# A change to a kernel

A Trainium2 kernel in raw Bass. Each change is traced through the code before it is run; then its result is given, and at the end why.

## The inputs

From the reference program:

~~~python
D_MODEL = 1024
BATCH = 1
SEQ = 512
DEPTH = 2
CHUNK = 64
LEFT_CHUNKS = 8
BAND_CHUNKS = LEFT_CHUNKS + 1
BAND_LEN = BAND_CHUNKS * CHUNK
HEAD_DIM = 64
MIX_A_WIDTH = D_MODEL // 2
MIX_B_WIDTH = D_MODEL - MIX_A_WIDTH
A_HEADS = MIX_A_WIDTH // HEAD_DIM
MAX_REL = 2 * CHUNK
SSM_GROUP = 16
SSM_GROUPS = MIX_B_WIDTH // SSM_GROUP
SSM_STATE = 64
DT_MIN = 1e-3
DT_MAX = 1e-1
C_WIDTH = D_MODEL
C_HEADS = C_WIDTH // HEAD_DIM
SB_BLOCK = 128
D_FF = -(-8 * D_MODEL // (3 * 256)) * 256
DEEPNORM_ALPHA = (2 * DEPTH) ** 0.25
DEEPNORM_BETA = (8 * DEPTH) ** -0.25
LN_EPS = 1e-5
N_EVEN = (DEPTH + 1) // 2
N_ODD = DEPTH // 2
EVEN_IN = 3 * MIX_A_WIDTH + MIX_B_WIDTH
ODD_IN = 3 * C_WIDTH
kernel_name = "hybrid_chunkattn_s5_stickbreak_deepnorm"
~~~

The reference program's inputs, by name, type and shape:

~~~text
x: float32 [1, 512, 1024]
even_w_in: float32 [1, 1024, 2048]
even_rel_bias: float32 [1, 8, 257]
ssm_lambda_re: float32 [1, 32, 64]
ssm_lambda_im: float32 [1, 32, 64]
ssm_b_re: float32 [1, 32, 64, 16]
ssm_b_im: float32 [1, 32, 64, 16]
ssm_c_re: float32 [1, 32, 16, 64]
ssm_c_im: float32 [1, 32, 16, 64]
ssm_d: float32 [1, 32, 16]
ssm_log_dt: float32 [1, 32]
ssm_glu_w: float32 [1, 512, 512]
ssm_glu_b: float32 [1, 512]
even_w_out: float32 [1, 1024, 1024]
odd_w_in: float32 [1, 1024, 3072]
odd_w_out: float32 [1, 1024, 1024]
ffn_w1: float32 [2, 1024, 2816]
ffn_w3: float32 [2, 1024, 2816]
ffn_w2: float32 [2, 2816, 1024]
ln_mix_g: float32 [2, 1024]
ln_mix_b: float32 [2, 1024]
ln_ffn_g: float32 [2, 1024]
ln_ffn_b: float32 [2, 1024]
~~~

## The kernel

This version passes the check below. Parts that the changes do not touch are left out, as marked.

~~~python
import math
from contextlib import ExitStack
import numpy as np
import concourse.bass as bass
from concourse import mybir
P = 128
D = 1024
S = 512
KT = D // P
NT = S // P
DFF = 2816
FT = DFF // P
WA = 512
AT = WA // P
HD = 64
A_HEADS = WA // HD
C_HEADS = D // HD
CHUNK = 64
MAX_REL = 2 * CHUNK
NREL = 2 * MAX_REL + 1
G, GI, PS = 32, 16, 64
PAIRS = G // 2
GQ = G // AT
PQ = PAIRS // AT
L = P // GI
NC = S // L
ALPHA = 4.0 ** 0.25
EPS = 1e-5
QSCALE = HD ** -0.5
MASKED = -1e30
WB = 1024
RAW = 3
WS = 5
TAIL = 4
ALU = mybir.AluOpType
ACT = mybir.ActivationFunctionType
F32 = mybir.dt.float32
F32R = mybir.dt.float32r
AX = mybir.AxisListType
# ... lines 40 to 42 left out
ROUNDER = 1.5 * 2.0 ** 23
PI_BELOW = 3.1415925
HEAD_PAIRS = C_HEADS // 2
PIECE = (((3, 0),), ((2, 0), (0, 384)), ((1, 0),))
PIECE_W = (512, 512, 256)
PIECES = 3 * HEAD_PAIRS
def build(nc, x, even_w_in, rel, lam_re, lam_im, b_re, b_im, c_re, c_im, d_skip, log_dt, glu_w, glu_b,
          even_w_out, odd_w_in, odd_w_out, w1, w3, w2, ln_mix_g, ln_mix_b, ln_ffn_g, ln_ffn_b, out):
    blocks = []
    def feature_tile(w, c0):
        blocks.append(w[:, c0:c0 + P].rearrange("(k p) n -> p k n", p=P))
    def row_tiles(w, r0, c0, cols):
        n = WB // cols
        blocks.append(w[r0:r0 + n * P, c0:c0 + cols].rearrange("(k p) n -> p k n", p=P))
# ... lines 57 to 65 left out
    GLU = len(blocks)
    for b in range(2):
        blocks.append(glu_w[0][:, b * 256:(b + 1) * 256].rearrange("(k p) n -> p k n", p=P))
    EOUT = len(blocks)
    for k in range(KT):
        row_tiles(ewo, k * P, 0, D)
    FFN = [len(blocks), 0]
    def ffn_blocks(layer):
        FFN[layer] = len(blocks)
        for m in range(FT):
            feature_tile(w1[layer], m * P)
            feature_tile(w3[layer], m * P)
        for k in range(FT):
            row_tiles(w2[layer], k * P, 0, D)
    ffn_blocks(0)
    OV = len(blocks)
    for k in range(KT):
        row_tiles(owi, k * P, 2 * D, D)
    OQK = len(blocks)
# ... lines 85 to 87 left out
    OOUT = len(blocks)
# ... lines 89 to 91 left out
    NBLK = len(blocks)
    ctx = ExitStack()
    with ctx:
        base = 16512
        fence = ctx.enter_context(nc.sbuf_tensor("fence", [P, (229344 - base) // 4], F32))
        at = [base]
        def put(name, shape, dt=F32, off=None):
            o = at[0] if off is None else off
            t = nc.alloc_sbuf_tensor_at(name, shape, dt, offset=o)
            size = (4 * int(np.prod(shape[1:])) + 31) // 32 * 32
            if off is None:
                at[0] += size
            return t, o + size
        def fixed(name, shape, dt=F32):
            return put(name, shape, dt)[0]
        raw = fixed("raw", [P, RAW, WB])
        whi = fixed("whi", [P, WS, WB], F32R)
# ... lines 109 to 129 left out
        def even(name, shape, dt=F32):
            t, e[0] = put(name, shape, dt, e[0])
            assert e[0] <= arena_end, (name, e[0] - arena_end)
            return t
        pt = even("pt", [P, NT, S])
        bias = even("bias", [P, 2, S])
# ... lines 136 to 194 left out
        ps = ctx.enter_context(nc.psum_tensor("ps", [P, 8, S], F32))
        psf = ps[:].rearrange("p b n -> p (b n)")
        u_dram = nc.dram_tensor("u_scratch", (AT, P, S), F32, kind="Internal").ap()
        y_dram = nc.dram_tensor("y_scratch", (AT, P, S), F32, kind="Internal").ap()
        rel_dram = nc.dram_tensor("rel_scratch", (A_HEADS, 5 * P), F32, kind="Internal").ap()
        def sem(name):
            return ctx.enter_context(nc.semaphore(name))
# ... lines 202 to 230 left out
            sem(n) for n in ("y_gelu", "y_hi", "y_ready", "glu_done", "glu_sig", "ob_ready", "ob_hi", "mix_b"))
        acc_done, var_ready, std_ready, rstd_ready, scaled, h_ready, h_last, lnp_landed, h_landed = (
            sem(n) for n in ("acc_done", "var_ready", "std_ready", "rstd_ready", "scaled", "h_ready", "h_last",
                             "lnp_landed", "h_landed"))
        silu_ready, g_ready, g_hi, g_lo = (sem(n) for n in ("silu_ready", "g_ready", "g_hi", "g_lo"))
        ov_out, qk_hi, qk_out = sem("ov_out"), sem("qk_hi"), sem("qk_out")
        z_done, beta_ready, keep_ready, k_ready, w_ready, wt_done, wt_act, wt_dve, opv_done, o_out, newest_ready = (
            sem(n) for n in ("z_done", "beta_ready", "keep_ready", "k_ready", "w_ready", "wt_done", "wt_act",
                             "wt_dve", "opv_done", "o_out", "newest_ready"))
        omix_hi, omix = sem("omix_hi"), sem("omix")
        early_done, early_added = sem("early_done"), sem("early_added")
        dve_self, act_self = sem("dve_self"), sem("act_self")
        out_stored = sem("out_stored")
        ITEMS = [(hd, i) for hd in range(A_HEADS) for i in range(NT)]
        TICKS = len(ITEMS) + NT - 1
        STEPS = 5
        TOEP = 16 * L * 2
        PERIOD = 7
        SSM_BANK = (7, 5)
        def ssm_steps(n):
            after = [(n // PERIOD - 1, 4)] if n % PERIOD == 0 else []
            now = [(n // PERIOD, n % PERIOD)] if n % PERIOD < 4 else []
            return [(q, st) for q, st in after + now if 0 <= q < AT]
        def ssm_read(q, st):
            k = STEPS * q + st
            return ssm_out[k % 2], k // 2 + 1
        X_USED = 24
        def qk_of(n):
            return n // 4 + 2 if n % 4 == 3 and n // 4 + 2 < 2 * AT else None
        EARLY_K = KT // 2
        MIX_AT = {20: range(EARLY_K), 22: (4, 5), 23: (6,)}
        EARLY_AT = {n: (2 * (n - 21), 2 * (n - 21) + 1) for n in range(21, 25)}
        EARLY = [(t, half) for t in range(NT) for half in range(2)]
        LEAD = 2
        def oqk_runs(n):
            p, r = divmod(n + 1, 3)
            runs = (((2 * p + 2, 0, 5),), ((2 * p + 2, 5, 8), (2 * p + 3, 0, 3)), ((2 * p + 3, 3, 8),))[r]
            return [run for run in runs if run[0] < 2 * KT]
        def oqk_ends(n):
            return [m for m, _, end in oqk_runs(n) if end == KT]
        def piece_cols(t, w):
            return t[:, 0:2 * w].rearrange("p (h x) -> p h x", h=2)
        def z_of(n):
            return ps[:, 2 * (n % 2):2 * (n % 2) + 2, 0:PIECE_W[n % 3]]
        def segments_upto(n):
            return sum(2 * len(PIECE[i % 3]) for i in range(n))
        def turned_out_by(n):
            return (wt_act, n // 3 + 1) if n % 3 == 1 else (wt_dve, n // 3 * 2 + (1 if n % 3 == 0 else 2))
        def qk_bank(n):
            return 7 if n == 1 else 6
        block = ctx.enter_context(nc.Block())
        @block.sync
        def _(sp_):
            eng = nc.sync
            issued = [0]
            def weights_upto(n):
                while issued[0] < min(n, NBLK):
                    b = issued[0]
                    if b >= RAW:
                        sp_.wait_ge(w_lo, b - RAW + 1)
                    src = blocks[b]
                    dst = raw[:, b % RAW, :].rearrange("p (k n) -> p k n", k=src.shape[1])
                    eng.dma_start(dst, src).then_inc(w_landed[b % RAW], 16)
                    issued[0] += 1
            xt = x[0].rearrange("(t p) d -> t p d", p=P)
            eng.dma_start(pl[:, 7, :], lam_re[0].rearrange("(a b) p -> a (b p)", b=2)).then_inc(lam_landed, 16)
            eng.dma_start(pl[:, 8, :], lam_im[0].rearrange("(a b) p -> a (b p)", b=2)).then_inc(lam_landed, 16)
            eng.dma_start(dt2[:], log_dt[0].rearrange("(a b) -> a b", b=2)).then_inc(lam_landed, 16)
            eng.dma_start(h[:, 0, :], xt[0]).then_inc(x_landed[0], 16)
            weights_upto(1)
            for t in range(1, NT):
                eng.dma_start(h[:, t, :], xt[t]).then_inc(x_landed[t], 16)
            weights_upto(2)
            eng.dma_start(bnr[:], b_re[0].rearrange("(a b) p i -> (b p) a i", b=2)).then_inc(b_landed, 16)
            eng.dma_start(bni[:], b_im[0].rearrange("(a b) p i -> (b p) a i", b=2)).then_inc(b_landed, 16)
            for dst, src in ((cdr, c_re), (cdi, c_im)):
                for dup in range(2):
                    eng.dma_start(dst[:, :, dup, :], src[0].rearrange("(t g) j p -> (g j) t p", g=GQ)).then_inc(
                        c_landed, 16)
            eng.dma_start(reltab[:], rel[0]).then_inc(rel_landed, 16)
            for b in range(2):
                eng.dma_start(dd[b * GI:(b + 1) * GI], d_skip[0].rearrange("(a b) j -> b a j", b=2)[b]
                              .partition_broadcast(GI)).then_inc(d_landed, 16)
            eng.dma_start(glub[:], glu_b[0].rearrange("(t p) -> p t", p=P), allow_slow_non_contiguous=True).then_inc(glub_landed, 16)
            weights_upto(5)
            for q in range(AT):
                weights_upto(q + 7)
                sp_.wait_ge(proj_out, q + 1)
                eng.dma_start(u_dram[q], uP[:].rearrange("p s c -> p (s c)")).then_inc(u_stored, 16)
                sp_.wait_ge(u_stored, 16 * (q + 1))
                src = u_dram[q].rearrange("(g i) (s c) -> s i g c", g=GQ, s=L)
                for s in range(L):
                    r = L - 1 - s
                    eng.dma_start(u8[GI * r:GI * (r + 1), q], src[s]).then_inc(u_landed[q], 16)
            def load_bias(hd):
                if hd >= 2:
                    sp_.wait_ge(s_biased, NT * (hd - 1))
                src = bass.AP(rel_dram.tensor, hd * 5 * P, [[1, P], [1, S]])
                eng.dma_start(bias[:, hd % 2, :], src).then_inc(bias_landed[hd % 2], 16)
# ... lines 330 to 357 left out
            for n in range(TICKS):
                if qk_of(n) is not None:
                    weights_upto(2 * AT + qk_of(n) + 7)
                if n % NT == 1 and 0 < n // NT < A_HEADS - 1:
                    load_bias(n // NT + 1)
                ssm_moves(ssm_steps(n))
            def load_norm(n):
                for i, p in enumerate([(ln_mix_g, ln_mix_b), (ln_ffn_g, ln_ffn_b)][n % 2]):
                    eng.dma_start(lnp[:, i, :], p[n // 2].partition_broadcast(P)).then_inc(lnp_landed, 16)
# ... lines 367 to 390 left out
        def _(pool):
# ... lines 392 to 406 left out
            def lower_upto(n):
                while split[0] < min(n, NBLK):
                    b = split[0]
                    pool.wait_ge(w_hi, b + 1)
                    eng.tensor_tensor(wlo[:, b % WS, :], raw[:, b % RAW, :], whi[:, b % WS, :].bitcast(F32),
                                      ALU.subtract).then_inc(w_lo, 1)
                    split[0] += 1
            own = [0]
            def link(ins):
                own[0] += 1
                ins.then_inc(pool_self, 1)
                pool.wait_ge(pool_self, own[0])
            def sum_of_products(o_, a, b, c, d, op, signal, value):
                n = int(np.prod(o_.shape[1:]))
                t0, t1 = (gt[:, k, 0:n].rearrange("p (a b c) -> p a b c", b=o_.shape[2], c=GI) for k in range(2))
                eng.tensor_tensor(t0, a, b, ALU.mult).then_inc(pool_self, 1)
                own[0] += 1
                link(eng.tensor_tensor(t1, c, d, ALU.mult))
                eng.tensor_tensor(o_, t0, t1, op).then_inc(signal, 1)
                pool.wait_ge(signal, value)
            def build_in(q):
                if q:
                    pool.wait_ge(ssm_done, STEPS * (q - 1) + 2)
                pq = slice(q * PQ, (q + 1) * PQ)
                sh = (P, PQ, L, GI)
                b_r = bbr[:, pq].unsqueeze(2).broadcast_to(sh)
                b_i = bbi[:, pq].unsqueeze(2).broadcast_to(sh)
                a_r, a_i = (pw[:, k, pq, 0:L].unsqueeze(3).broadcast_to(sh) for k in range(2))
                sum_of_products(wnr[:], b_r, a_r, b_i, a_i, ALU.subtract, wn_ready, 2 * q + 1)
                sum_of_products(wni[:], b_r, a_i, b_i, a_r, ALU.add, wn_ready, 2 * q + 2)
# ... lines 437 to 457 left out
            for n in range(TICKS):
                if n % PERIOD == 2 and n // PERIOD + 1 < AT:
                    build_in(n // PERIOD + 1)
                if n and n % PERIOD == 0 and n // PERIOD < AT:
                    build_out(n // PERIOD)
                if qk_of(n) is not None:
                    lower_upto(2 * AT + qk_of(n) + 5)
            def norm(n, f):
                lower_upto(f + 1)
                for t in range(NT - 1):
                    if t == NT - 2:
                        lower_upto(f + 2)
                    pool.wait_ge(scaled, (NT - 1) * n + t + 1)
                    if t == 0:
                        pool.wait_ge(lnp_landed, 32 * (n + 1))
                    eng.tensor_tensor(h[:, t, :], h[:, t, :], lnp[:, 1, :], ALU.add).then_inc(h_ready, 1)
# ... lines 474 to 476 left out
            for n in range(PIECES):
                for m in oqk_ends(n):
                    lower_upto(min(OQK + m + WS + 1, OOUT + WS))
            lower_upto(OOUT + WS)
            norm(2, FFN[1])
            norm(3, NBLK)
        @block.scalar
        def _(act):
# ... lines 485 to 487 left out
            def upper_upto(n):
                while rounded[0] <= min(n, NBLK - 1):
                    b = rounded[0]
                    act.wait_ge(w_landed[b % RAW], 16 * (b // RAW + 1))
                    if b >= WS:
                        act.wait_ge(w_used, b - WS + 1)
                    eng.copy(whi[:, b % WS, :], raw[:, b % RAW, :]).then_inc(w_hi, 1)
                    rounded[0] += 1
            def link(ins):
                own[0] += 1
                ins.then_inc(act_self, 1)
                act.wait_ge(act_self, own[0])
            def upper_x(n, t):
                act.wait_ge(turned, NT * n + t + 1)
                eng.copy(xhi[:, :, t * P:(t + 1) * P],
                         psf[:, 2 * t * S:2 * (t + 1) * S].rearrange("p (k n) -> p k n", k=KT)).then_inc(x_hi, 1)
# ... lines 504 to 537 left out
            def ssm_outs(steps):
                for q, s in steps:
                    k = STEPS * q + s
                    bank = ps[:, SSM_BANK[k % 2], :]
                    if s in (0, 1):
                        act.wait_ge(ssm_done, k + 1)
                        eng.copy((winr, wini)[s][:].rearrange("p a n -> p (a n)"), bank).then_inc(ssm_out[k % 2], 1)
                    if s == 4:
                        act.wait_ge(ssm_done, k + 1)
                        if q:
                            act.wait_ge(y_stored, 16 * q)
                        eng.copy(y8[:].rearrange("p g c -> p (g c)"), bank).then_inc(ssm_out[k % 2], 1)
            def qk_out(n):
                if n % 2 == 0:
                    project_out(AT + n, qT[:, n // 2, :].rearrange("p (t n) -> p t n", n=P)[:, :, ::-1], QSCALE)
                else:
                    project_out(AT + n, kT[:, n // 2, :])
# ... lines 555 to 557 left out
            for n in range(2):
                upper_upto(2 * AT + n + 4)
                qk_out(n)
            def softmax_exp(n):
                w = (ITEMS[n][1] + 1) * P
                act.wait_ge(s_negmax, n + 1)
                eng.activation(sc[:, n % 3, 0:w], sc[:, n % 3, 0:w], ACT.Exp, bias=sm[:, n % 3, 1:2],
                               accum_out=sm[:, n % 3, 2:3]).then_inc(s_exp, 1)
            def turned_out(n):
                hd, i = ITEMS[n]
                act.wait_ge(pt_done, n + 1)
                if hd and i == 0:
                    act.wait_ge(pv_done, hd)
                eng.copy(pt[:, 0:i + 1, i * P:(i + 1) * P],
                         ps[:, 2 + n % 2, 0:(i + 1) * P].rearrange("p (j n) -> p j n", n=P)[:, :, ::-1]).then_inc(
                             pt_out, 1)
            def pair_keep(j):
                act.wait_ge(pv_done, 2 * j + 2)
                if j == 0:
                    act.wait_ge(u_stored, 16 * AT)
                    act.wait_ge(bd_ready, 4)
                eng.copy(kept[:, j, :], ps[:, 6, :]).then_inc(ao_kept, 1)
            def pair_upper(j):
                if j < 2:
                    act.wait_ge(ao_kept, j + 1)
                else:
                    act.wait_ge(pv_done, 2 * j + 2)
                act.wait_ge(w_used, GLU)
                eng.copy(xhi[:, j, :], kept[:, j, :] if j < 2 else ps[:, 6, :]).then_inc(ao_hi, 1)
# ... lines 587 to 593 left out
            for n in range(TICKS):
# ... lines 595 to 599 left out
                if qk_of(n) is not None:
                    qk_out(qk_of(n))
                    upper_upto(2 * AT + qk_of(n) + 5)
                if n in (10, 18):
# ... lines 604 to 630 left out
            def norm(n, f):
                def std(t):
                    act.wait_ge(var_ready, NT * n + t + 1)
                    eng.activation(lns[:, t, 1:2], lns[:, t, 0:1], ACT.Sqrt).then_inc(std_ready, 1)
                for t in range(NT - 1):
                    if n < 3 and t == 2:
                        upper_x(n + 1, 0)
                        upper_x(n + 1, 1)
# ... lines 639 to 647 left out
            def product(first, nk):
                for k in range(nk):
                    upper_upto(first + k)
# ... lines 651 to 661 left out
                    eng.copy(ghi[:, m, :], gt[:, m % 2, :]).then_inc(g_hi, 1)
                product(f + 2 * FT, FT)
            product(EOUT, KT)
            upper_upto(FFN[0])
            norm(0, FFN[0])
            ffn(0)
            upper_upto(OV)
            norm(1, OV)
            product(OV, KT)
            upper_upto(OQK + 3)
            act.wait_ge(w_used, OV + KT)
            for t in (3, 0, 1, 2):
                eng.copy(ov[:, t, :], psf[:, 2 * t * S:2 * (t + 1) * S]).then_inc(ov_out, 1)
            def stick_gates(n):
                w = PIECE_W[n % 3]
                act.wait_ge(z_done, n + 1)
                if n >= 2:
                    act.wait_ge(k_ready, segments_upto(n - 1))
                eng.activation(piece_cols(keep[:, n % 2], w), z_of(n), ACT.Sigmoid, scale=-1.0).then_inc(keep_ready, 1)
                if n >= 2:
                    act.wait_ge(w_ready, n - 1)
                eng.activation(piece_cols(beta[:, n % 2], w), z_of(n), ACT.Sigmoid).then_inc(beta_ready, 1)
            def weights_out(n):
                act.wait_ge(wt_done, n + 1)
                act.wait_ge(opv_done, n // 3)
                for i, x0 in PIECE[n % 3]:
                    ins = eng.copy(wT[:, :, 0:i + 1, i * P:(i + 1) * P],
                                   ps[:, 4:6, x0:x0 + (i + 1) * P].rearrange("p h (j x) -> p h j x", x=P))
                ins.then_inc(wt_act, 1)
            def oqk_outs(n):
                act.wait_ge(w_used, OQK + n + 1)
                if n >= 4 and n % 2 == 0:
                    act.wait_ge(z_done, 3 * (n // 2 - 1))
                hi = oqk_hi[:, n // 2 % 2, n % 2, :]
                if n % 2 == 0:
                    eng.mul(hi, ps[:, qk_bank(n), :], QSCALE).then_inc(qk_hi, 1)
                else:
                    eng.copy(hi, ps[:, qk_bank(n), :]).then_inc(qk_hi, 1)
            def pair_out(j):
                act.wait_ge(opv_done, j + 1)
                eng.copy(oatt[:, j, :], ps[:, 7, :]).then_inc(o_out, 1)
            def mix_upper(j):
                act.wait_ge(o_out, j + 1)
                act.wait_ge(w_used, OOUT)
                eng.copy(xhi[:, j, :], oatt[:, j, :]).then_inc(omix_hi, 1)
            for n in range(LEAD):
                upper_upto(OQK + n + 4)
                oqk_outs(n)
            for n in range(-1, PIECES + 1):
                if n + 1 < PIECES:
                    stick_gates(n + 1)
                if n >= 5 and n % 3 == 2:
                    pair_out((n - 5) // 3)
                for m in oqk_ends(n):
                    oqk_outs(m)
                    upper_upto(min(OQK + m + WS, OOUT + WS - 1))
                for j in MIX_AT.get(n, ()):
                    mix_upper(j)
                if n > 0 and (n - 1) % 3 == 1:
                    weights_out(n - 1)
            upper_upto(OOUT + 6)
            pair_out(KT - 1)
            mix_upper(KT - 1)
            upper_upto(OOUT + 7)
            upper_upto(FFN[1])
            norm(2, FFN[1])
            ffn(1)
            norm(3, NBLK)
        @block.vector
        def _(dve):
            eng = nc.vector
            own = [0]
            def count(ins):
                own[0] += 1
                ins.then_inc(dve_self, 1)
            def settle():
                dve.wait_ge(dve_self, own[0])
            def link(ins):
                count(ins)
                settle()
            def tt(o_, a, b, op):
                return eng.tensor_tensor(o_, a, b, op)
            def lower_x(n, t):
                dve.wait_ge(x_hi, NT * n + t + 1)
                cols = slice(t * P, (t + 1) * P)
                tt(xlo[:, :, cols], psf[:, 2 * t * S:2 * (t + 1) * S].rearrange("p (k n) -> p k n", k=KT),
                   xhi[:, :, cols].bitcast(F32), ALU.subtract).then_inc(x_ready, 1)
            def products4(a_r, a_i, b_r, b_i, n, shape):
                v4 = [t[:, 0:n] if len(shape) == 1 else
                      t[:, 0:n].rearrange("p (a b) -> p a b", b=shape[-1]) if len(shape) == 2 else
                      t[:, 0:n].rearrange("p (a b c) -> p a b c", b=shape[-2], c=shape[-1]) for t in t4]
                for o_, (a, b) in zip(v4, ((a_r, b_r), (a_i, b_i), (a_r, b_i), (a_i, b_r))):
                    count(tt(o_, a, b, ALU.mult))
                settle()
                return v4
            def cmul(o_r, o_i, a_r, a_i, b_r, b_i, n, shape):
                v4 = products4(a_r, a_i, b_r, b_i, n, shape)
                count(tt(o_r, v4[0], v4[1], ALU.subtract))
                count(tt(o_i, v4[2], v4[3], ALU.add))
                settle()
            AR, AI, FR, FI, M8, CS, SN, LR, LI, M, MAG, TH, RS, RC, A, B, C_, D_ = range(18)
            dve.wait_ge(lam_landed, 48)
            dve.wait_ge(dt_ready, 1)
            dtb = dt2[:].unsqueeze(2).broadcast_to((PAIRS, 2, PS))
            def q_(i):
                return pl[:, i, :]
            def q2(i):
                return pl[:, i, :].rearrange("a (b p) -> a b p", b=2)
            tt(q2(M), q2(LR), dtb, ALU.mult).then_inc(m_ready, 1)
            link(tt(q2(TH), q2(LI), dtb, ALU.mult))
            link(eng.tensor_scalar(q_(A), q_(TH), 1 / (2 * math.pi), ROUNDER, ALU.mult, ALU.add))
            link(eng.tensor_scalar(q_(A), q_(A), ROUNDER, None, ALU.subtract))
            for part in (TWO_PI_1, TWO_PI_2, TWO_PI_3):
                link(eng.scalar_tensor_tensor(out=q_(TH), in0=q_(A), scalar=-part, in1=q_(TH),
                                              op0=ALU.mult, op1=ALU.add))
            link(eng.tensor_scalar(q_(RS), q_(TH), PI_BELOW, -PI_BELOW, ALU.min, ALU.max))
            link(eng.tensor_scalar(q_(RC), q_(RS), -1.0, None, ALU.mult))
            link(tt(q_(RC), q_(RC), q_(RS), ALU.min))
            eng.tensor_scalar(q_(RC), q_(RC), math.pi / 2, None, ALU.add).then_inc(arg_ready, 1)
            for t in range(NT):
# ... lines 782 to 829 left out
            def wide(i, n):
                return par[:, i, :].unsqueeze(2).broadcast_to((P, PAIRS, n))
            dve.wait_ge(b_landed, 32)
            cmul(bbr[:], bbi[:], bnr[:], bni[:], wide(FR, GI), wide(FI, GI), PAIRS * GI, (PAIRS, GI))
# ... lines 834 to 858 left out
            while n < NC:
# ... lines 860 to 862 left out
                for lo in range(0, n, 16):
                    w = min(n, 16)
                    cmul(phr[:, :, n + lo:n + lo + w], phi[:, :, n + lo:n + lo + w], phr[:, :, lo:lo + w],
                         phi[:, :, lo:lo + w], a[0].unsqueeze(2).broadcast_to((P, PAIRS, w)),
# ... lines 867 to 869 left out
            def rotate(q, part):
# ... lines 871 to 873 left out
                def flat(t):
                    return t[:].rearrange("p a c -> p (a c)")
                if part == 0:
                    count(eng.tensor_copy(decay[:, :, 1:], par[:, M8, pq].unsqueeze(2).broadcast_to((P, PQ, NC - 1))))
# ... lines 878 to 896 left out
            def ssm_vector(n):
                for q, s in ssm_steps(n):
                    k = STEPS * q + s
                    if s == 3:
# ... lines 901 to 906 left out
                        tt(gk[:, :, 0, :], gk[:, :, 0, :], dd[:, q * PQ:(q + 1) * PQ, :],
                           ALU.add).then_inc(gk_ready, 1)
                if n // PERIOD < AT and 2 <= n % PERIOD <= 4:
                    rotate(n // PERIOD, n % PERIOD - 2)
            dve.wait_ge(const_ready, 6)
# ... lines 912 to 924 left out
            def normalised(n):
                w = (ITEMS[n][1] + 1) * P
                dve.wait_ge(s_exp, n + 1)
                link(eng.reciprocal(sm[:, n % 3, 3:4], sm[:, n % 3, 2:3]))
                eng.tensor_scalar(sc[:, n % 3, 0:w], sc[:, n % 3, 0:w], sm[:, n % 3, 3:4], None,
                                  ALU.mult).then_inc(p_ready, 1)
            def pair_lower(j):
                dve.wait_ge(ao_hi, j + 1)
                tt(xlo[:, j, :], kept[:, j, :] if j < 2 else ps[:, 6, :], xhi[:, j, :].bitcast(F32), ALU.subtract).then_inc(ao_out, 1)
# ... lines 934 to 954 left out
            def norm(n):
                dve.wait_ge(lnp_landed, 32 * (n + 1))
                def statistics(t):
                    if t < NT - 1:
                        dve.wait_ge(acc_done, (NT - 1) * n + t + 1)
                    else:
                        dve.wait_ge(w_used, (EOUT + KT, FFN[0] + 3 * FT, OOUT + KT, FFN[1] + 3 * FT)[n])
                    link(eng.scalar_tensor_tensor(out=h[:, t, :], in0=h[:, t, :], scalar=1.0 if n == 2 else ALPHA,
                                                  in1=psf[:, 2 * t * S:2 * (t + 1) * S], op0=ALU.mult, op1=ALU.add))
                    for c in range(2):
                        count(eng.bn_stats(stats[:, t, c, :], h[:, t, c * S:(c + 1) * S]))
                    settle()
                    link(eng.bn_aggr(mv[:, t, :], stats[:, t].rearrange("p a b -> p (a b)")))
                    eng.tensor_scalar(lns[:, t, 0:1], mv[:, t, 1:2], EPS, None, ALU.add).then_inc(var_ready, 1)
                def centre(t):
                    link(eng.scalar_tensor_tensor(out=h[:, t, :], in0=h[:, t, :], scalar=mv[:, t, 0:1],
                                                  in1=lnp[:, 0, :], op0=ALU.subtract, op1=ALU.mult))
                    dve.wait_ge(std_ready, NT * n + t + 1)
                    if t < NT - 1:
                        eng.reciprocal(lns[:, t, 2:3], lns[:, t, 1:2]).then_inc(rstd_ready, 1)
                    else:
                        link(eng.reciprocal(lns[:, t, 2:3], lns[:, t, 1:2]))
                        eng.scalar_tensor_tensor(out=h[:, t, :], in0=h[:, t, :], scalar=lns[:, t, 2:3],
                                                 in1=lnp[:, 1, :], op0=ALU.mult, op1=ALU.add).then_inc(h_last, 1)
                for t in range(NT):
                    statistics(t)
                    centre(t)
                    if n < 3 and 1 <= t <= 2:
                        lower_x(n + 1, t - 1)
                if n < 3:
                    lower_x(n + 1, 2)
                    lower_x(n + 1, 3)
            def ffn(layer):
                for m in range(FT):
                    c = layer * FT + m
                    dve.wait_ge(silu_ready, c + 1)
                    dve.wait_ge(w_used, FFN[layer] + 2 * m + 2)
                    if m >= 2:
                        dve.wait_ge(g_lo, c - 1)
                    tt(gt[:, m % 2, :], ps[:, 2 * (m % 2) + 1, :], sg[:, m % 2, :], ALU.mult).then_inc(g_ready, 1)
                    dve.wait_ge(g_hi, c + 1)
                    tt(glo[:, m, :], gt[:, m % 2, :], ghi[:, m, :].bitcast(F32), ALU.subtract).then_inc(g_lo, 1)
# ... lines 997 to 1000 left out
            def stick_weights(n):
# ... lines 1002 to 1006 left out
                for head in range(2):
                    for i, x0 in PIECE[n % 3]:
                        width = (i + 1) * P
                        a = head * w + x0
                        z = min(a + width, 2 * S - 1)
                        eng.tensor_tensor_scan(part[:, a:z][:, ::-1], gate[:, a + 1:z + 1][:, ::-1],
                                               newest[:, S - width:S - width + z - a][:, ::-1], 0.0, ALU.mult,
# ... lines 1014 to 1017 left out
            def weights_out(n):
                dve.wait_ge(wt_done, n + 1)
                if n >= 3:
                    dve.wait_ge(opv_done, n // 3)
                for i, x0 in PIECE[n % 3]:
                    eng.tensor_copy(wT[:, :, 0:i + 1, i * P:(i + 1) * P],
                                    ps[:, 4:6, x0:x0 + (i + 1) * P].rearrange("p h (j x) -> p h j x", x=P)
                                    ).then_inc(wt_dve, 1)
            def qk_lower(n):
                dve.wait_ge(qk_hi, n + 1)
                hi = oqk_hi[:, n // 2 % 2, n % 2, :].bitcast(F32)
                lo = oqk_lo[:, n // 2 % 2, n % 2, :]
                eng.scalar_tensor_tensor(out=lo, in0=ps[:, qk_bank(n), :], scalar=QSCALE if n % 2 == 0 else 1.0, in1=hi,
                                         op0=ALU.mult, op1=ALU.subtract).then_inc(qk_out, 1)
            for n in range(LEAD):
                qk_lower(n)
            def mix_lower(j):
                dve.wait_ge(omix_hi, j + 1)
                tt(xlo[:, j, :], oatt[:, j, :], xhi[:, j, :].bitcast(F32), ALU.subtract).then_inc(omix, 1)
            def early_add(i):
                t, half = EARLY[i]
                c = slice(half * S, (half + 1) * S)
                if i < len(EARLY) - 1:
                    dve.wait_ge(early_done, i + 1)
                else:
                    dve.wait_ge(w_used, OOUT + EARLY_K)
                eng.scalar_tensor_tensor(out=h[:, t, c], in0=h[:, t, c], scalar=ALPHA, in1=ps[:, 6, :], op0=ALU.mult,
                                         op1=ALU.add).then_inc(early_added, 1)
# ... lines 1046 to 1049 left out
            for n in range(-1, PIECES + 1):
# ... lines 1051 to 1057 left out
                if early:
                    early_add(early[0])
                if n > 0 and (n - 1) % 3 != 1:
                    weights_out(n - 1)
                if early:
# ... lines 1063 to 1069 left out
        def _(pe):
            eng = nc.tensor
            def three(o_, w_hi_, w_lo_, x_hi_, x_lo_, start, stop):
                eng.matmul(o_, w_hi_, x_hi_, start=start, stop=False)
                eng.matmul(o_, w_hi_, x_lo_, start=False, stop=False)
                return eng.matmul(o_, w_lo_, x_hi_, start=False, stop=stop)
            def feature_major(b, o_, hi, lo, nk=KT, col=0, cols=P, ready=None):
                pe.wait_ge(w_lo, b + 1)
                wh = whi[:, b % WS, :].rearrange("p (k n) -> p k n", k=nk)
                wl = wlo[:, b % WS, :].rearrange("p (k n) -> p k n", k=nk)
                c = slice(col, col + P)
                for k in range(nk):
                    if ready:
                        ready(k)
                    mm = three(o_, wh[:, k, c], wl[:, k, c], hi[:, k, :], lo[:, k, :], k == 0, k == nk - 1)
                return mm
            def token_rows(b, k, r, width, hi, lo, t, bank, n_half, start, stop):
                c = slice(t * P, (t + 1) * P)
                for half in range(n_half):
                    w = slice(r * width + half * S, r * width + half * S + S)
                    o_ = ps[:, bank + half, :]
                    eng.matmul(o_, hi[:, k, c], whi[:, b % WS, w], start=start, stop=False)
                    eng.matmul(o_, hi[:, k, c], wlo[:, b % WS, w], start=False, stop=False)
                    mm = eng.matmul(o_, lo[:, k, c], whi[:, b % WS, w], start=False, stop=stop)
                return mm
            def turn(n, t):
                for k in range(KT):
                    mm = eng.transpose(psf[:, 2 * t * S + k * P:2 * t * S + (k + 1) * P],
                                       h[:, t, k * P:(k + 1) * P], ident[:])
                mm.then_inc(turned, 1)
            def turn_normed(n, t):
                if t < NT - 1:
                    pe.wait_ge(h_ready, (NT - 1) * (n - 1) + t + 1)
                else:
                    pe.wait_ge(h_last, n)
                turn(n, t)
            def token_major(first, nk, hi, lo, norm_n, ready=None, order=(0, 1, 2, 3), before=None, k0=0):
                for k in range(k0, nk - TAIL):
# ... lines 1108 to 1110 left out
                    for t in order:
                        if k == 0 and before:
                            before(t)
                        mm = token_rows(first + k, k, 0, D, hi, lo, t, 2 * t, 2, k == k0, False)
                    mm.then_inc(w_used, 1)
                for t in range(NT):
                    for k in range(nk - TAIL, nk):
                        if t == 0:
                            pe.wait_ge(w_lo, first + k + 1)
                            if ready:
                                ready(k)
                        if k == k0 and before:
                            before(t)
                        mm = token_rows(first + k, k, 0, D, hi, lo, t, 2 * t, 2, k == k0, k == nk - 1)
                        if t == NT - 1 and k < nk - 1:
                            mm.then_inc(w_used, 1)
                        if t >= 2 and k == nk - TAIL + 1 and norm_n < 3:
                            turn_normed(norm_n + 1, t - 2)
                    if t < NT - 1:
                        mm.then_inc(acc_done, 1)
                mm.then_inc(w_used, 1)
                return mm
            pe.wait_ge(const_ready, 6)
            for t in range(NT):
# ... lines 1135 to 1137 left out
            def project(n, b):
                if n >= 2:
                    pe.wait_ge(proj_out, n - 1)
                mm = feature_major(b, ps[:, 4 + n % 2, :], xhi, xlo)
                mm.then_inc(w_used, 1)
# ... lines 1143 to 1164 left out
            def qk_part(n, part):
                b = 2 * AT + n
                if part == 0:
                    pe.wait_ge(proj_out, 3 if n == 0 else AT + n if n > 1 else 1)
                    pe.wait_ge(w_lo, b + 1)
                for k in (2 * part, 2 * part + 1):
                    c = slice(k * P, (k + 1) * P)
                    mm = three(ps[:, 6 if n == 1 else 4, :], whi[:, b % WS, c], wlo[:, b % WS, c], xhi[:, k, :],
                               xlo[:, k, :], k == 0, k == KT - 1)
                if part == 3:
                    mm.then_inc(w_used, 1)
# ... lines 1176 to 1226 left out
            def scores(n):
                hd, i = ITEMS[n]
                rows = slice((hd % 2) * HD, (hd % 2 + 1) * HD)
                if i == 0 and hd % 2 == 0:
                    pe.wait_ge(proj_out, AT + hd + 2)
                if n >= 2:
                    pe.wait_ge(s_biased, n - 1)
                eng.matmul(ps[:, n % 2, 0:(i + 1) * P], qT[rows, hd // 2, i * P:(i + 1) * P],
                           kT[rows, hd // 2, 0:(i + 1) * P], start=True, stop=True).then_inc(s_done, 1)
            def turn_probs(n):
                hd, i = ITEMS[n]
                pe.wait_ge(p_ready, n + 1)
                if n >= 2:
                    pe.wait_ge(pt_out, n - 1)
                for j in range(i + 1):
                    mm = eng.transpose(ps[:, 2 + n % 2, j * P:(j + 1) * P], sc[:, n % 3, j * P:(j + 1) * P], ident[:])
                mm.then_inc(pt_done, 1)
            def head_out(hd):
                rows = slice((hd % 2) * HD, (hd % 2 + 1) * HD)
                pe.wait_ge(pt_out, NT * (hd + 1))
                if hd in (2, 4):
                    pe.wait_ge(ao_kept, hd // 2)
                if hd == 6:
                    pe.wait_ge(ao_out, hd // 2)
                for j in range(NT):
                    mm = eng.matmul(ps[rows, 6, j * P:S], v[:, j, hd * HD:(hd + 1) * HD], pt[:, j, j * P:S],
                                    start=(j == 0), stop=(j == NT - 1))
                mm.then_inc(pv_done, 1)
            for n in range(TICKS):
                if n < len(ITEMS):
                    scores(n)
                if n >= 6 and n % NT == 2:
                    head_out((n - 6) // NT)
                if 0 <= n - 2 < len(ITEMS):
# ... lines 1261 to 1264 left out
            def y_is_ready(k):
                pe.wait_ge(y_ready, k + 1)
# ... lines 1267 to 1274 left out
            def mix_ready(k):
                if k >= AT:
                    pe.wait_ge(mix_b, k - AT + 1)
            def glu_banks_read(t):
                if t == 2:
                    pe.wait_ge(glu_sig, AT)
            token_major(EOUT, KT, xhi, xlo, 0, mix_ready, (0, 1, 3, 2), glu_banks_read)
            def overlapped(n, parts):
                pe.wait_ge(x_ready, NT * n + 2)
                for i, part in enumerate(parts):
                    part(0)
                    if i in (1, 2):
                        turn_normed(n, i + 1)
                pe.wait_ge(x_ready, NT * (n + 1))
                for part in parts:
                    part(1)
            def ffn(layer):
                f = FFN[layer]
                def half_unit(m, part):
                    b = f + 2 * m + part
                    wh = whi[:, b % WS, :].rearrange("p (k n) -> p k n", k=KT)
                    wl = wlo[:, b % WS, :].rearrange("p (k n) -> p k n", k=KT)
                    def run(half):
                        c = slice(half * 2 * P, (half + 1) * 2 * P)
                        if half == 0:
                            pe.wait_ge(w_lo, b + 1)
                        for k in range(KT):
                            mm = three(ps[:, 2 * m + part, c], wh[:, k], wl[:, k], xhi[:, k, c], xlo[:, k, c],
                                       k == 0, k == KT - 1)
                        if half:
                            mm.then_inc(w_used, 1)
                    return run
                overlapped(2 * layer + 1, [half_unit(m, part) for m in range(2) for part in range(2)])
                for m in range(2, FT):
                    c = layer * FT + m
                    for part in range(2):
                        b = f + 2 * m + part
                        if part == 0:
                            pe.wait_ge(g_ready, c - 1)
                        mm = feature_major(b, ps[:, 2 * (m % 2) + part, :], xhi, xlo)
                        mm.then_inc(w_used, 1)
                def ready(k):
                    pe.wait_ge(g_lo, layer * FT + k + 1)
                def before(t):
                    if t == 0:
                        pe.wait_ge(g_ready, (layer + 1) * FT)
                token_major(f + 2 * FT, FT, ghi, glo, 2 * layer + 1, ready, order=(2, 3, 0, 1), before=before)
            ffn(0)
            def v_part(k):
                def run(half):
                    if half == 0:
                        pe.wait_ge(w_lo, OV + k + 1)
                    for t in (2 * half, 2 * half + 1):
                        mm = token_rows(OV + k, k, 0, D, xhi, xlo, t, 2 * t, 2, k == 0, k == KT - 1)
                    if half:
                        mm.then_inc(w_used, 1)
                return run
            overlapped(2, [v_part(k) for k in range(KT // 2)])
            for k in range(KT // 2, KT):
                for half in range(2):
                    v_part(k)(half)
            def oqk(n, k0=0, k1=KT):
                b = OQK + n
                if k0 == 0:
                    if n > 1:
                        pe.wait_ge(qk_out, n if n > 2 else 1)
                    else:
                        pe.wait_ge(ov_out, 1)
                    pe.wait_ge(w_lo, b + 1)
                wh = whi[:, b % WS, :].rearrange("p (k n) -> p k n", k=KT)
                wl = wlo[:, b % WS, :].rearrange("p (k n) -> p k n", k=KT)
                for k in range(k0, k1):
                    mm = three(ps[:, qk_bank(n), :], wh[:, k], wl[:, k], xhi[:, k, :], xlo[:, k, :], k == 0,
                               k == KT - 1)
                if k1 == KT:
                    mm.then_inc(w_used, 1)
            def pair_rows(head):
                return slice(head * HD, (head + 1) * HD)
            def stick_scores(n):
                p = n // 3
                if n % 3 == 0:
                    pe.wait_ge(qk_out, 2 * p + 2)
                if n >= 2:
                    pe.wait_ge(beta_ready, n - 1)
                for i, x0 in PIECE[n % 3]:
                    queries, keys = slice(i * P, (i + 1) * P), slice(0, (i + 1) * P)
                    for turn_, (q_, k_) in enumerate(((oqk_hi, oqk_hi), (oqk_hi, oqk_lo), (oqk_lo, oqk_hi))):
                        for head in range(2):
                            rows = pair_rows(head)
                            mm = eng.matmul(ps[:, 2 * (n % 2) + head, x0:x0 + (i + 1) * P], q_[rows, p % 2, 0, queries],
                                            k_[rows, p % 2, 1, keys], start=turn_ == 0, stop=turn_ == 2)
                mm.then_inc(z_done, 1)
            def stick_turn(n):
                w = PIECE_W[n % 3]
                pe.wait_ge(w_ready, n + 1)
                if n:
                    pe.wait_ge(*turned_out_by(n - 1))
                for head in range(2):
                    for x0 in range(0, w, P):
                        mm = eng.transpose(ps[:, 4 + head, x0:x0 + P], wq[:, n % 2, head * w + x0:head * w + x0 + P],
                                           ident[:])
                mm.then_inc(wt_done, 1)
            def stick_out(p):
                pe.wait_ge(*turned_out_by(3 * p + 1))
                pe.wait_ge(*turned_out_by(3 * p + 2))
                if p:
                    pe.wait_ge(o_out, p)
                for j in range(NT):
                    for head in range(2):
                        hd = 2 * p + head
                        mm = eng.matmul(ps[pair_rows(head), 7, j * P:S], ov[:, j, hd * HD:(hd + 1) * HD],
                                        wT[:, head, j, j * P:S], start=(j == 0), stop=(j == NT - 1))
                mm.then_inc(opv_done, 1)
            def early_part(i):
                t, half = EARLY[i]
                if i:
                    pe.wait_ge(early_added, i)
                else:
                    pe.wait_ge(omix, EARLY_K)
                    pe.wait_ge(qk_out, 2 * KT)
                for k in range(EARLY_K):
                    b = OOUT + k
                    if i == 0:
                        pe.wait_ge(w_lo, b + 1)
                    c, w = slice(t * P, (t + 1) * P), slice(half * S, (half + 1) * S)
                    eng.matmul(ps[:, 6, :], xhi[:, k, c], whi[:, b % WS, w], start=k == 0, stop=False)
                    eng.matmul(ps[:, 6, :], xhi[:, k, c], wlo[:, b % WS, w], start=False, stop=False)
                    mm = eng.matmul(ps[:, 6, :], xlo[:, k, c], whi[:, b % WS, w], start=False,
                                    stop=k == EARLY_K - 1)
                    if i == len(EARLY) - 1 and k < EARLY_K - 1:
                        mm.then_inc(w_used, 1)
                mm.then_inc(w_used if i == len(EARLY) - 1 else early_done, 1)
            for n in range(LEAD):
                oqk(n)
            pe.wait_ge(ov_out, NT)
            for n in range(-1, PIECES + 1):
                if n + 1 < PIECES:
                    stick_scores(n + 1)
                runs = oqk_runs(n)
                early = EARLY_AT.get(n, ())
                if runs:
                    oqk(*runs[0])
                if early:
                    early_part(early[0])
                if n >= 4 and n % 3 == 1:
                    stick_out((n - 4) // 3)
                if 0 <= n - 1 < PIECES:
                    stick_turn(n - 1)
                if runs[1:]:
                    oqk(*runs[1])
                if early:
                    early_part(early[1])
            def mixed_rows(t, k):
                return token_rows(OOUT + k, k, 0, D, xhi, xlo, t, 2 * t, 2, k == EARLY_K, k == KT - 1)
            for k in range(EARLY_K, KT - 1):
                pe.wait_ge(omix, k + 1)
# ... lines 1431 to 1441 left out
            pe.wait_ge(early_added, len(EARLY))
            pe.wait_ge(o_out, HEAD_PAIRS)
            for t in range(2, NT):
                for k in range(EARLY_K, KT):
# ... lines 1446 to 1453 left out
_INS = ["x", "even_w_in", "even_rel_bias", "ssm_lambda_re", "ssm_lambda_im", "ssm_b_re", "ssm_b_im", "ssm_c_re",
        "ssm_c_im", "ssm_d", "ssm_log_dt", "ssm_glu_w", "ssm_glu_b", "even_w_out", "odd_w_in", "odd_w_out",
        "ffn_w1", "ffn_w3", "ffn_w2", "ln_mix_g", "ln_mix_b", "ln_ffn_g", "ln_ffn_b"]
def kernel(**inputs):
# ... lines 1458 to 1461 left out
    for name in _INS:
        a = np.ascontiguousarray(inputs[name])
        arrays[f"in_{name}"] = a
        args.append(nc.dram_tensor(f"in_{name}", a.shape, mybir.dt.from_np(a.dtype), kind="ExternalInput").ap())
    out = nc.dram_tensor("out", (1, S, D), F32, kind="ExternalOutput").ap()
    build(nc, *args, out)
    r = _run(nc, [arrays], core_ids=[0])
    return r.results[0]["out"]
~~~

## The check

Each version is built for the chip and then run in the instruction-level simulator with its race detector on. The run must end, and the outputs must be finite and agree with the reference within bounds. A version can fail by a data race, a semaphore race, a deadlock, NaN or inf, wrong values, a read of memory that it has not written, or a refusal by the build. The simulator fills memory that was never written with NaN and refuses most reads of bytes that still belong to an earlier tile.

## Change 1, to the kernel above

~~~diff
--- before.py
+++ after.py
@@ -277,7 +277,7 @@
         def turned_out_by(n):
             return (wt_act, n // 3 + 1) if n % 3 == 1 else (wt_dve, n // 3 * 2 + (1 if n % 3 == 0 else 2))
         def qk_bank(n):
-            return 7 if n == 1 else 6
+            return 7 - n % 2
         block = ctx.enter_context(nc.Block())
         @block.sync
         def _(sp_):
@@ -708,10 +708,10 @@
                 upper_upto(OQK + n + 4)
                 oqk_outs(n)
             for n in range(-1, PIECES + 1):
+                if n >= 5 and n % 3 == 2:
+                    pair_out((n - 5) // 3)
                 if n + 1 < PIECES:
                     stick_gates(n + 1)
-                if n >= 5 and n % 3 == 2:
-                    pair_out((n - 5) // 3)
                 for m in oqk_ends(n):
                     oqk_outs(m)
                     upper_upto(min(OQK + m + WS, OOUT + WS - 1))
@@ -1337,7 +1337,9 @@
                 b = OQK + n
                 if k0 == 0:
                     if n > 1:
-                        pe.wait_ge(qk_out, n if n > 2 else 1)
+                        pe.wait_ge(qk_out, n - 1)
+                        if n % 2 == 0 and n >= 6:
+                            pe.wait_ge(o_out, n // 2 - 2)
                     else:
                         pe.wait_ge(ov_out, 1)
                     pe.wait_ge(w_lo, b + 1)
@@ -1377,6 +1379,7 @@
             def stick_out(p):
                 pe.wait_ge(*turned_out_by(3 * p + 1))
                 pe.wait_ge(*turned_out_by(3 * p + 2))
+                pe.wait_ge(qk_out, min(2 * p + 5, 2 * KT))
                 if p:
                     pe.wait_ge(o_out, p)
                 for j in range(NT):
~~~

### Trace

1. Hunks in order.
 - `qk_bank`: even blocks now use PSUM bank 7 and odd blocks bank 6. Before, only block 1 used bank 7.
 - Scalar loop: `pair_out` (reads bank 7, increments `o_out`) moves ahead of `stick_gates(n + 1)`.
 - `oqk`: the `qk_out` threshold for n > 1 becomes n-1, and even n >= 6 also waits `o_out >= n//2 - 2`.
 - `stick_out`: adds `qk_out >= min(2p+5, 16)`.

2. Schedule of `oqk_runs` on the tensor queue. n=-1: (2,0,5). n=0: (2,5,8),(3,0,3). n=1: (3,3,8). n=2: (4,0,5). n=3: (4,5,8),(5,0,3). n=4: (5,3,8), then `stick_out(0)`. n=5: (6,0,5). In general block 2p+2 runs over ticks 3p-1 and 3p, and `stick_out(p-1)` runs at 3p+1. The last blocks are 14 (ticks 17, 18) and 15 (ticks 18, 19).

3. Are the first two blocks safe in swapped banks? The scalar copy order `(3, 0, 1, 2)` reads banks 6 and 7 first, so `ov_out >= 1` frees both. Block 0 in bank 7 and block 1 in bank 6 follow that wait.

4. Does `qk_out >= n-1` free the bank? Block 2 waits for 1, so block 0 has been read from bank 7. Block 3 waits for 2, so block 1 has left bank 6. Block 15 waits for 14, so block 13 has left bank 6. The increment sits on `qk_lower`, which follows `qk_hi`, so the scalar read is covered too. Both readers and the writer call `qk_bank(n)`. While block n is written its neighbour n-1 is read in the other bank, so the collision rule on the Trainium skill's PSUM page is kept.

5. Can block 6 overwrite pair 0 in bank 7? `stick_out(0)` precedes it, and `pair_out(0)` reads it. The wait is `o_out >= 6//2-2 = 1`. Block 8 waits for 2, and `stick_out(1)` at tick 7 precedes its tick 8. Block 14 waits for 5, and the latest preceding output is pair 4 at tick 16. Block 4 needs none, since no `stick_out` precedes it. The `o_out` wait closes this direction.

6. Can `stick_out` overwrite a block still being read? `stick_out(0)` follows block 4, and `qk_out >= 5` includes `qk_lower(4)`. `stick_out(5)` at tick 19 waits for 15, which includes block 14. Pairs 6 and 7 wait for 16. The threshold never exceeds the 16 blocks.

7. Could an accumulation group be cut by another `start=True` in its bank, as the skill's PSUM page warns? Block 4 spans ticks 2 and 3 in bank 7, and `stick_out(0)` opens only at tick 4. Block 14 ends at 18 and `stick_out(5)` opens at 19. Odd blocks span two ticks in bank 6, and `early_part` enters bank 6 only at tick 21 after `qk_out >= 16`. No block's group interleaves with a pair's or `early_part`'s.

8. Deadlock through `o_out`? The tensor engine at tick 5 issues `stick_scores(6)` and then waits for pair 0. The scalar engine reaches `pair_out(0)` first in its tick 5. Its tick 4 needs z piece 5 and block 5, both issued by tensor tick 4, plus `upper_upto(OQK + 10)`, whose slot wait is `w_used >= OQK + 6`, met by block 5. With gates first the scalar would have waited on piece 6, also issued already. The generic case repeats: block 2p+2 at tick 3p-1 needs `pair_out(p-2)`, at scalar tick 3p-1.

9. Does the moved `pair_out(j)` wait on anything behind it? `stick_out(j)`, tensor tick 3j+4, needs `wt_act` j+1 from scalar tick 3j+2, `wt_dve` 2j+2 from vector tick 3j+3, and `qk_out` 2j+5. The vector work for piece 3j+2 needs gates up to piece 3j+3, not gate 3j+6. For j=6, tick 22 first runs `early_part(2)`, needing adds of tick 21. The later `mix_upper` calls, starting at tick 20, read `o_out` values already produced.

10. Does `qk_out >= 5` come too early? The vector loop's `qk_lower` lines are left out. The old block 5 needed the same value at tensor tick 3, before `stick_turn(3)`; the new wait is at tick 4 and also before `stick_turn(3)`. No earlier demand arises.

11. Do weaker waits expose `oqk_hi` or `oqk_lo`? Writing block 4 into slot 0 requires `z_done >= 3`, after all pieces of pair 0. The vector low half follows `qk_hi`. `stick_scores` keeps `qk_out >= 2p+2`. These guards are independent of the change.

12. Counting: `qk_out` is incremented only by the vector queue and `o_out` only by scalar. Each wait is a monotone threshold on one producer. After the loop, `mixed_rows` for tile 3 takes banks 6 and 7 behind `early_added` and `o_out >= HEAD_PAIRS`.

13. Weighing: no fault was found. The riskiest access is the even `oqk` block writing bank 7 between pair outputs; `pe.wait_ge(o_out, n // 2 - 2)` and the new wait in `stick_out` close it on both sides. The forecast is a pass, with residual doubt from left-out vector lines.

Verdict before the run: it passes the check (chance of passing: 93 in 100).

### Result

The version passed the check. It also gave the right result on a Trainium2 chip.

## Why change 1 passed

A near version deadlocked:

~~~text
DeadlockException: Deadlock detected!
simulate(): machine quiescent with 19 timeline(s) still parked — deadlock:
  core 0 I-1106: parked on SemWait { wait: SyncWait { sync_type: semaphore, id: 103, ant_name: Some("w_hi"), wait_mode: sem_ge_imm, wait_value: Some(110), wait_reg: None }, receive_overhead_ns: 35 }
  core 0 I-2060: parked on SemWait { wait: SyncWait { sync_type: semaphore, id: 198, ant_name: Some("wt_done"), wait_mode: sem_ge_imm, wait_value: Some(2), wait_reg: None }, receive_overhead_ns: 4 }
[cut]
~~~

From that version to this one:

~~~diff
--- before.py
+++ after.py
@@ -1339,6 +1339,6 @@
                     if n > 1:
                         pe.wait_ge(qk_out, n - 1)
-                        if n % 2 == 0 and n > 2:
-                            pe.wait_ge(o_out, n // 2 - 1)
+                        if n % 2 == 0 and n >= 6:
+                            pe.wait_ge(o_out, n // 2 - 2)
                     else:
                         pe.wait_ge(ov_out, 1)
~~~

The schedule could break most easily at the even blocks that share bank 7 with the pair outputs. Block 2p+2 starts at tensor tick 3p-1 and `stick_out(p-1)` runs at 3p+1. The newest pair in bank 7 when block n starts is therefore n//2-3, and `pe.wait_ge(o_out, n // 2 - 2)` from block 6 on waits for exactly its copy.

The near version waited for one pair more, and from block 4. At tick 2, block 4 waited for `o_out >= 1`, but `stick_out(0)` is issued at tick 4 on the same in-order queue. `stick_turn(1)` stands behind the blocked `oqk(*runs[0])` of tick 2, so `wt_done` stops at 1. This is the message's `wt_done` wait for 2, likely that of `weights_out(1)` on the scalar engine. The `w_hi` wait for 110 is likely Pool's `lower_upto`, starved behind it.

In the other direction, `pe.wait_ge(qk_out, min(2 * p + 5, 2 * KT))` holds pair p back until block 2p+4 has been read. The deciding rule comes from the code: an engine cannot wait on a result of its own later instruction.

The trace in hindsight. The forecast was right. Step 5 decided it with step 2's ticks: block 6 needs pair 0, block 14 needs pair 4, and block 4 needs none. Step 8 showed that the wait can be met, which is what the near version lacked. Recounted: block 14 at ticks 17 and 18, `stick_out(5)` at 19 with threshold 15, and `w_used >= OQK + 6` for `upper_upto(OQK + 10)`. Step 10 noted that the lines calling `qk_lower` in the loop are left out; it compared the demand with the old one instead. The pass in the simulator and the right result on the chip settle that doubt.

To carry over. When a bank is shared between two producers on one queue, list the ticks of both and check that each new wait names only the latest result issued before it. One count too low can let an unread bank be overwritten, and one so high that it names a result of the engine's own later instruction deadlocks.
